# A change to a kernel

A Trainium2 kernel in Tile. Each change is traced through the code before it is run; then its result is given, and at the end why.

## The inputs

From the reference program:

~~~python
D_MODEL = 1024
BATCH = 1
SEQ = 512
DEPTH = 1
CHUNK = 64
CONV_CH = D_MODEL
CONV_WIDTH = 31
SG_WIDTH = D_MODEL
SG_HEADS = 8
SG_HEAD_DIM = SG_WIDTH // SG_HEADS
SG_BLOCK = 128
N_GROUPS = 4
EXPERTS_PER_GROUP = 8
N_EXPERTS = N_GROUPS * EXPERTS_PER_GROUP
TOP_K = 2
D_EXPERT = D_MODEL // 2
EXPERT_BLOCK = 256
IN_COLS = 2 * CONV_CH + 2 * SG_WIDTH + 2 * D_MODEL
EPS = 1e-6
kernel_name = "hybrid_conformer_gmlp_hmoe_block"
_drawn_inputs = setup_inputs
def setup_inputs(seed: int = 0) -> dict:
    key = jax.random.key(seed)
    ks = jax.random.split(key, 28)
    L, D = DEPTH, D_MODEL
    nrm = lambda k, shape, s: jax.random.normal(k, shape, jnp.float32) * s
    return {
        "x": nrm(ks[0], (BATCH, SEQ, D), 1.0),
        "norm_mix_g": 1.0 + nrm(ks[1], (L, D), 0.02),
        "w_in": nrm(ks[2], (L, D, IN_COLS), D ** -0.5),
        "b_in": nrm(ks[3], (L, IN_COLS), 0.02),
        "conv_w": nrm(ks[4], (L, CONV_WIDTH, CONV_CH), CONV_WIDTH ** -0.5),
        "conv_b": nrm(ks[5], (L, CONV_CH), 0.02),
        "conv_ln_g": 1.0 + nrm(ks[6], (L, CONV_CH), 0.02),
        "conv_ln_b": nrm(ks[7], (L, CONV_CH), 0.02),
        "w_conv_out": nrm(ks[8], (L, CONV_CH, D), CONV_CH ** -0.5),
        "b_conv_out": nrm(ks[9], (L, D), 0.02),
        "sg_ln_g": 1.0 + nrm(ks[10], (L, SG_WIDTH), 0.02),
        "sg_ln_b": nrm(ks[11], (L, SG_WIDTH), 0.02),
        "w_sg": nrm(ks[12], (L, SG_HEADS, SG_BLOCK, SG_BLOCK), SG_BLOCK ** -0.5),
        "b_sg": 1.0 + nrm(ks[13], (L, SG_HEADS, SG_BLOCK), 0.02),
        "w_sg_out": nrm(ks[14], (L, SG_WIDTH, D), SG_WIDTH ** -0.5),
        "b_sg_out": nrm(ks[15], (L, D), 0.02),
        "w_out": nrm(ks[16], (L, D, D), D ** -0.5),
        "b_out": nrm(ks[17], (L, D), 0.02),
        "norm_ffn_g": 1.0 + nrm(ks[18], (L, D), 0.02),
        "w_router_group": nrm(ks[19], (L, D, N_GROUPS), D ** -0.5),
        "b_router_group": nrm(ks[20], (L, N_GROUPS), 0.01),
        "w_router_expert": nrm(ks[21], (L, D, N_EXPERTS), D ** -0.5),
        "b_router_expert": nrm(ks[22], (L, N_EXPERTS), 0.01),
        "w_expert_gate": nrm(ks[23], (L, N_EXPERTS, D, D_EXPERT), D ** -0.5),
        "w_expert_up": nrm(ks[24], (L, N_EXPERTS, D, D_EXPERT), D ** -0.5),
        "w_expert_down": nrm(ks[25], (L, N_EXPERTS, D_EXPERT, D), D_EXPERT ** -0.5),
        "norm_final_g": 1.0 + nrm(ks[26], (D,), 0.02),
    }
def setup_inputs(seed=0):
    import zlib
    import numpy as np
    out = dict(_drawn_inputs(seed))
    spreads = {}
    factors = {'conv_ln_g': 17.69,
     'conv_ln_b': 19.413,
     'b_conv_out': 13.057,
     'sg_ln_g': 23.862,
     'sg_ln_b': 22.137,
     'b_sg': 21.276,
     'b_router_group': 34.952,
     'b_router_expert': 23.284,
     'norm_final_g': 7.834,
     'conv_b': 2.85,
     'b_sg_out': 8.0,
     'b_out': 7.282,
     'norm_ffn_g': 6.158}
    for name, (base, spread) in spreads.items():
        noise = np.random.default_rng([zlib.crc32(name.encode()), seed]).standard_normal(out[name].shape)
        drawn = base * np.exp(spread * noise) if base else spread * noise
        out[name] = __import__('jax').numpy.asarray(drawn.astype(out[name].dtype))
    for name, factor in factors.items():
        out[name] = (out[name] * factor).astype(out[name].dtype)
    return out
~~~

## The kernel

This version passes the check below. Parts that the changes do not touch are left out, as marked.

~~~python
from contextlib import ExitStack
import numpy as np
import concourse.bass as bass
import concourse.tile as tile
from concourse import mybir
F32 = mybir.dt.float32
FR = mybir.dt.float32r
I32 = mybir.dt.int32
F16 = mybir.dt.float16
AF = mybir.ActivationFunctionType
ALU = mybir.AluOpType
AX = mybir.AxisListType
PSUM = bass.MemoryType.PSUM
DRAM = bass.MemoryType.DRAM
T, D, NB, KT, H, CW = 512, 1024, 4, 8, 8, 31
NE, NG, EPG, DE = 32, 4, 8, 512
NCH = 36
NS, NBIG, DEEP = 2, 17, 2
ORDER = "sb" * 3 + "sbb" * 6 + "s" * 6
EPS = 1e-6
PAD = CW - 1
BIG = 1.0e30
(V_BA1, V_BA2, V_BU, V_BGB, V_BGA, V_BCO, V_BSO, V_CB, V_CG, V_CBB, V_SG, V_SB) = range(12)
R_GM, R_BV, R_GF, R_BO, R_GN, R_BS, R_BR = (0, 1024, 2048, 3072, 4096, 5120, 6144)
ROWS = 6144 + 36
def pack(x, norm_mix_g, w_in, b_in, conv_w, conv_b, conv_ln_g, conv_ln_b, w_conv_out, b_conv_out,
# ... lines 27 to 32 left out
    def proj(w):
        return w[0].reshape(KT, 128, 8, 128).transpose(2, 1, 0, 3)
    def chunk(t0, t1):
        return np.concatenate([t0, t1], axis=2).reshape(128, 2048)
# ... lines 37 to 49 left out
    cw = a["conv_w"][0].reshape(CW, 8, 128).transpose(2, 1, 0).reshape(128, 8 * CW)
    wr = np.concatenate([a["w_router_group"][0], a["w_router_expert"][0]], axis=1)
    wr = wr.reshape(KT, 128, 36).transpose(1, 0, 2).reshape(128, KT * 36)
    cst = np.concatenate([np.stack(vs).transpose(2, 0, 1).reshape(128, 96), cw, wr], axis=1)
    rows = np.concatenate([a["norm_mix_g"][0], bi[3].reshape(-1), a["norm_ffn_g"][0], a["b_out"][0],
                           a["norm_final_g"], a["b_sg"][0].reshape(-1), a["b_router_group"][0],
                           a["b_router_expert"][0]])[None]
    wsg = a["w_sg"][0].transpose(2, 0, 1).reshape(128, 1024)
    gu = np.stack([a["w_expert_gate"][0], a["w_expert_up"][0]], axis=1).reshape(NE, 2, 2, 4, 128, DE)
    gu = gu.transpose(0, 2, 4, 1, 3, 5).reshape(NE, 2, 128, 4096)
    dn = a["w_expert_down"][0].reshape(NE, 1, 4, 128, D).transpose(0, 1, 3, 2, 4).reshape(NE, 1, 128, 4096)
    wexp = np.concatenate([gu, dn], axis=1)
    return {"x": a["x"][0], "wmix": np.stack(ch), "cst": cst, "rows": rows, "wsg": wsg, "wexp": wexp}
def body(tc, nc, d, out, dbg=None):
    es = ExitStack()
    pe, act, dve, pool, sp = nc.tensor, nc.scalar, nc.vector, nc.gpsimd, nc.sync
    dbg = dbg or {}
    x, wmix, cst, rows, wsg, wexp = (d[k] for k in ("x", "wmix", "cst", "rows", "wsg", "wexp"))
    def mk(name, bufs=1, **k):
        return es.enter_context(tc.tile_pool(name=name, bufs=bufs, **k))
    keep = mk("keep")
    mp, mq = ExitStack(), ExitStack()
    big = mq.enter_context(tc.tile_pool(name="big", bufs=3))
    wsp = mq.enter_context(tc.tile_pool(name="wsp", bufs=3))
    stg = mq.enter_context(tc.tile_pool(name="stg", bufs=2))
    tmp = mp.enter_context(tc.tile_pool(name="tmp", bufs=2, side="right"))
    ddr = mk("ddr", space=DRAM)
    es.enter_context(tc.manual_schedule())
    h2d = ddr.tile([T, D], F32, name="h2d")
    yd = ddr.tile([2 * T, D], F32, name="yd")
    ident = keep.tile([128, 128], F32, name="ident")
    cs = keep.tile([128, 96 + 8 * CW + KT * 36], F32, name="cs")
    eps = keep.tile([128, 1], F32, name="eps")
    vec = lambda v, j: cs[:, v * 8 + j:v * 8 + j + 1]
    cw = lambda j, t: cs[:, 96 + j * CW + t:96 + j * CW + t + 1]
    wr = cs[:, 96 + 8 * CW:].rearrange("p (k c) -> p k c", k=KT)
    def rowb(c0, n):
        return bass.AP(tensor=rows.tensor, offset=rows.offset + c0, ap=[[0, 128], [1, n]])
    def rsqrt(dst, v, tmp, scale=1.0):
        act.activation(dst, v, AF.Sqrt, bias=eps, scale=scale)
        dve.tensor_scalar(tmp, v, scale, EPS, ALU.mult, ALU.add)
        dve.reciprocal(dst, dst)
        dve.scalar_tensor_tensor(tmp, dst, -0.5, tmp, ALU.mult, ALU.mult)
        dve.tensor_tensor(tmp, tmp, dst, ALU.mult)
        dve.scalar_tensor_tensor(dst, tmp, 1.5, dst, ALU.add, ALU.mult)
    ps = mk("ps", 6, space=PSUM)
    ps2 = mk("ps2", 2, space=PSUM)
    def acc():
        return ps.tile([128, 512], F32, name="acc", tag="acc")
    def aux():
        return ps2.tile([128, 512], F32, name="aux", tag="aux")
    F, HI, LO = {}, {}, {}
    def stage(i):
        if i < NCH:
            F[i] = stg.tile([128, 2048], F32, name=f"f{i}", tag="f")
            sp.dma_start(F[i], wmix[i])
    def split_into(i, src, np_, he=None):
        HI[i] = wsp.tile([128, 2048], FR, name=f"hi{i}", tag="hi")
        LO[i] = wsp.tile([128, 2048], FR, name=f"lo{i}", tag="lo")
        if he is None:
            act.activation(HI[i], src, AF.Copy)
        else:
            he.tensor_copy(HI[i], src)
        n = 2048 - np_
# ... lines 114 to 116 left out
        if np_:
            pool.tensor_tensor(LO[i][:, n:], src[:, n:], h[:, n:], ALU.subtract)
    def split(i, np_=1024, he=None):
        if i < NCH:
            split_into(i, F[i], np_, he)
    def w3(i):
        r = lambda t: t.rearrange("p (k c) -> p k c", k=KT)
        return r(HI[i]), r(LO[i])
    xs = big.tile([128, NB, D], F32, name="xs", tag="st")
    gr = tmp.tile([1, D], F32, name="gr", tag="wg", bufs=1)
# ... lines 127 to 135 left out
    vali = keep.tile([128, 8], F32, name="vali")
    slot = keep.tile([128, 128], F32, name="slot")
    i8 = keep.tile([128, 8], F32, name="i8")
    for t_, pat, base, mul in ((vali, [[128, 8]], 1, 1), (slot, [[1, 128]], 0, 0), (i8, [[1, 8]], 0, 0)):
        pool.iota(t_, pattern=pat, base=base, channel_multiplier=mul, allow_small_or_imprecise_dtypes=True)
    dve.tensor_scalar(ident, slot, 1.0, vali[:, 0:1], ALU.add, ALU.is_equal)
    desc = keep.tile([128, NE], F32, name="desc")
    pool.iota(desc, pattern=[[-1, NE]], base=NE, channel_multiplier=0, allow_small_or_imprecise_dtypes=True)
    dve.tensor_scalar(desc, desc, 1.0 / 64, None, ALU.mult)
    kre, kce, hf01 = (keep.tile([128, n], F32, name=q) for q, n in (("kre", NE), ("kce", 2), ("hf01", 1)))
# ... lines 146 to 151 left out
    ones = keep.tile([128, 128], F32, name="ones")
    pool.memset(ones, 1.0)
    gp = [aux(), aux()]
    for hf in range(2):
        pe.matmul(gp[hf], ones[:1], gr[:, hf * 512:hf * 512 + 512], start=True, stop=True)
    tri16 = keep.tile([128, 128], F16, name="tri16")
    ones16 = keep.tile([128, 128], F16, name="ones16")
    ecol = keep.tile([NE, 128], F16, name="ecol")
# ... lines 160 to 162 left out
    st = tmp.tile([128, 3 * NB + 1], F32, name="st1", tag="st1", bufs=1)
    act.activation(st[:, 3 * NB:], eps, AF.Sqrt)
    hT = big.tile([128, 2, KT, T], FR, name="hT", tag="st")
    cv = big.tile([128, 2, KT, T], F32, name="cv", tag="st")
    cA, cY = cv[:, 0], cv[:, 1]
    def evac_hl(hi, lo, p):
        act.activation(hi, p, AF.Copy)
        dve.tensor_tensor(lo, p, hi.bitcast(F32), ALU.subtract)
    def head_a(b):
        sq = tmp.tile([128, D], F32, name="sq", tag="bv", bufs=1)
        act.activation(sq, xs[:, b], AF.Square, accum_out=st[:, b:b + 1])
        rsqrt(st[:, NB + b:NB + b + 1], st[:, b:b + 1], st[:, 2 * NB + b:2 * NB + b + 1], 1.0 / D)
    def head_s(b):
        for hf in range(2):
            xx = xs[:, b, hf * 512:hf * 512 + 512]
            dve.scalar_tensor_tensor(xx, xx, st[:, NB + b:NB + b + 1], gp[hf], ALU.mult, ALU.mult)
    def head_b(b):
        for hf in range(2):
            p = acc()
            for k in range(4):
                kk = hf * 4 + k
                pe.transpose(p[:, k * 128:(k + 1) * 128], xs[:, b, kk * 128:(kk + 1) * 128], ident)
            pv = p.rearrange("p (k t) -> p k t", k=4)
            evac_hl(hT[:, 0, hf * 4:hf * 4 + 4, b * 128:(b + 1) * 128],
                    hT[:, 1, hf * 4:hf * 4 + 4, b * 128:(b + 1) * 128], pv)
# ... lines 188 to 191 left out
    head_s(1)
    split(0, 1024, pool)
    head_b(1)
    head_a(2)
# ... lines 196 to 199 left out
    SC = {}
    brb = keep.tile([128, 36], F32, name="brb")
    gfp = keep.tile([128, 8], F32, name="gfp")
    def spatial_load():
        sp.dma_start(brb, rowb(R_BR, 36))
        sp.dma_start(gfp, bass.AP(tensor=rows.tensor, offset=rows.offset + R_GF, ap=[[1, 128], [128, 8]]))
        dve.tensor_tensor(wr, wr, gfp.unsqueeze(2).to_broadcast([128, KT, 36]), ALU.mult)
        SC["wg"] = tmp.tile([128, H, 128], F32, name="wg", tag="wg", bufs=1)
        sp.dma_start(SC["wg"], wsg.rearrange("p (h q) -> p h q", h=H))
        pool.memset(SC["wg"][64:128, :, 0:64], 0.0)
        SC["bv"] = tmp.tile([128, D], F32, name="bv", tag="bv", bufs=1)
        sp.dma_start(SC["bv"], rowb(R_BV, D))
        SC["TT"] = tmp.tile([128, H, 128], F32, name="TT", tag="TT", bufs=1)
        sp.dma_start(SC["TT"], rowb(R_BS, D).rearrange("p (h q) -> p h q", h=H))
    def spatial():
        wg, TT = SC["wg"], SC["TT"]
        for hf in range(2):
            p = aux()
            pe.matmul(p, ones, wg[:, hf * 4:hf * 4 + 4], start=True, stop=True)
            for k in range(4):
                h = hf * 4 + k
                dve.scalar_tensor_tensor(TT[:, h], p[:, k * 128:(k + 1) * 128], vec(V_SB, h), TT[:, h],
                                         ALU.mult, ALU.add)
    bg, BI = [], [0]
    def run_bg(n):
        for _ in range(n):
            live = [q for q in bg if q]
            if not live:
                return
            i = BI[0] % min(len(live), 2)
            live[i].pop(0)()
            BI[0] += 1
    bgp = []
    def run_bgp(n):
        for _ in range(min(n, len(bgp))):
            bgp.pop(0)()
    def taps_pool(j):
        def tap(s_):
            def f():
                q = tmp.tile([128, T], F32, name="q", tag="sgt")
                t = PAD - s_
                if s_ == 0:
                    act.activation(cY[:, j], cA[:, j], AF.Identity, scale=cw(j, t), bias=vec(V_CB, j))
                else:
                    act.activation(q[:, s_:], cA[:, j, :T - s_], AF.Copy, scale=cw(j, t))
                    pool.tensor_tensor(cY[:, j, s_:], cY[:, j, s_:], q[:, s_:], ALU.add)
            return f
        for t in range(CW):
            bgp.append(tap(t))
    def taps(j):
        def tap(s_):
            def f():
                t = PAD - s_
                if s_ == 0:
                    dve.tensor_scalar(cY[:, j], cA[:, j], cw(j, t), vec(V_CB, j), ALU.mult, ALU.add)
                else:
                    dve.scalar_tensor_tensor(cY[:, j, s_:], cA[:, j, :T - s_], cw(j, t), cY[:, j, s_:],
                                             ALU.mult, ALU.add)
            return f
        bg.append([tap(t) for t in range(CW)])
    def mm_feat(p, hi, lo, mv):
        n = 0
        for k in range(KT):
            for w, m in ((hi, 0), (hi, 1), (lo, 0)):
                pe.matmul(p, w[:, k], mv[:, m, k], start=n == 0, stop=n == 3 * KT - 1)
                n += 1
    def mm_tok(p, hi, lo, mv, b):
        n = 0
        bs = slice(b * 128, (b + 1) * 128)
        for k in range(KT):
            for w, m in ((hi, 0), (lo, 0), (hi, 1)):
                pe.matmul(p[:, :256], mv[:, m, k, bs], w[:, k], start=n == 0, stop=n == 3 * KT - 1)
                n += 1
    def pre(i):
        split(i + 2, 1024 if i < 1 else 2048)
        stage(i + 4)
    def unit_a(i):
        j = i
        hi, lo = w3(i)
        p1, p2 = acc(), acc()
        if i == 0:
            def part(b, n, w, m):
                bs = slice(b * 256, (b + 1) * 256)
                for p, c in ((p1, 0), (p2, 128)):
                    for k in range(KT):
                        pe.matmul(p[:, bs], w[:, k, c:c + 128], hT[:, m, k, bs], start=n + k == 0,
                                  stop=n == 2 and k == KT - 1)
            for b in range(2):
                part(b, 0, hi, 0)
# ... lines 289 to 294 left out
            pre(i)
        else:
            pre(i)
            mm_feat(p1, hi[:, :, :128], lo[:, :, :128], hT)
            mm_feat(p2, hi[:, :, 128:], lo[:, :, 128:], hT)
        run_bg(14)
        run_bgp(5)
        sg = tmp.tile([128, T], F32, name="sg", tag="sg")
        act.activation(sg, p2, AF.Sigmoid, bias=vec(V_BA2, j))
        dve.scalar_tensor_tensor(cA[:, j], p1, vec(V_BA1, j), sg, ALU.add, ALU.mult)
        taps(j) if j > 1 else taps_pool(j)
        if i == 0:
            stage(3)
        if i == 1:
            spatial_load()
        if i == 6:
            spatial()
    V = keep.tile([128, NB, D], F32, name="V", tag="X")
    vst = tmp.tile([128, NB, 2, 6], F32, name="vst", tag="vst", bufs=1)
    vmv = tmp.tile([128, NB, 2], F32, name="vmv", tag="vmv", bufs=1)
    vrs = tmp.tile([128, 2, NB], F32, name="vrs", tag="vrs", bufs=1)
    def unit_v(i):
        c = i - 8
        hi, lo = w3(i)
        pre(i)
        for b in range(NB):
            p = acc()
            mm_tok(p, hi, lo, hT, b)
            run_bg(2)
            run_bgp(1)
            vv = V[:, b, c * 256:(c + 1) * 256]
            dve.tensor_tensor(vv, p[:, :256], SC["bv"][:, c * 256:(c + 1) * 256], ALU.add)
            act.activation(vv, vv, AF.Gelu)
            if c % 2:
                dve.bn_stats(vst[:, b, c // 2], V[:, b, (c // 2) * 512:(c // 2) * 512 + 512])
        if c == 3:
            for b in range(NB):
                dve.bn_aggr(vmv[:, b], vst[:, b])
            rsqrt(vrs[:, 0], vmv[:, :, 1], vrs[:, 1])
            for b in range(NB):
                dve.tensor_scalar(V[:, b], V[:, b], vmv[:, b, 0:1], vrs[:, 0, b:b + 1], ALU.subtract, ALU.mult)
    def evac_s(hl, j, s):
        act.activation(hl[:, 0, j], s, AF.Copy)
        dve.tensor_tensor(hl[:, 1, j], s, hl[:, 0, j].bitcast(F32), ALU.subtract)
    S = {}
    UU = {}
    def unit_u(i):
        hi, lo = w3(i)
        pre(i)
        if i == 12:
            S["s"] = big.tile([128, 2, KT, T], FR, name="sT", tag="st")
        for q in range(2):
# ... lines 347 to 351 left out
            u = tmp.tile([128, T], F32, name="u", tag="sg")
# ... lines 353 to 356 left out
    def unit_s(i):
        for q in range(2):
# ... lines 359 to 363 left out
            s1 = tmp.tile([128, NB, 128], F32, name="s1", tag="s1")
# ... lines 365 to 370 left out
    SG = {}
    def unit_g(i, vb):
        hi, lo = w3(i)
        pre(i)
        for q in range(2):
            j = ((i - 16) % 8 // 2) * 2 + q
            p = acc()
            mm_feat(p, hi[:, :, q * 128:q * 128 + 128], lo[:, :, q * 128:q * 128 + 128], hT)
            if i == 16 and q == 0:
                unit_s(15)
            run_bg(8)
            SG[j] = tmp.tile([128, T], F32, name="sgt", tag="sgt")
            act.activation(SG[j], p, AF.Sigmoid, bias=vec(vb, j))
    def unit_yb(i):
# ... lines 385 to 388 left out
        if i == 17:
            S["mB"] = keep.tile([128, KT, T], F32, name="mB", tag="X")
# ... lines 391 to 396 left out
    def unit_ya(i):
        hi, lo = w3(i)
        pre(i)
        if i == 25:
            S["m"] = big.tile([128, 2, KT, T], FR, name="mT", tag="st")
        for q in range(2):
# ... lines 403 to 405 left out
            m = tmp.tile([128, T], F32, name="m", tag="s1")
# ... lines 407 to 409 left out
    def colsum(src):
        p = aux()
        for k in range(KT):
            g = 32 * (k % 4)
            pe.matmul(p[g:g + 32], ones[:, :32], src[:, k], start=k < 4, stop=k >= 4, skip_group_check=True)
        q = tmp.tile([128, T], F32, name="cs", tag="s1")
        act.activation(q, p, AF.Copy, scale=1.0 / 32)
        return q
    def colsum2(q):
        p = aux()
        pe.matmul(p, ones, q, start=True, stop=True)
        return p
    def conv_ln_mean():
        run_bg(1000)
        run_bgp(100)
        S["q"] = colsum(cY)
    def conv_ln_d():
        p = colsum2(S["q"])
        for k in range(KT):
            dve.scalar_tensor_tensor(cY[:, k], p, -1.0 / D, cY[:, k], ALU.mult, ALU.add)
            act.activation(cA[:, k], cY[:, k], AF.Square)
    def conv_ln_var():
        S["q"] = colsum(cA)
    def conv_ln_z():
        p = colsum2(S["q"])
        r = tmp.tile([128, 2, T], F32, name="crs", tag="bv", bufs=1)
        rsqrt(r[:, 0], p, r[:, 1], 1.0 / D)
        for k in range(KT):
            dve.tensor_tensor(cY[:, k], cY[:, k], r[:, 0], ALU.mult)
            act.activation(cY[:, k], cY[:, k], AF.Silu, bias=vec(V_CBB, k), scale=vec(V_CG, k))
    def conv_ln_out():
        S["y"] = big.tile([128, 2, KT, T], FR, name="yT", tag="st")
        for k in range(KT):
            evac_s(S["y"], k, cY[:, k])
# ... lines 444 to 460 left out
    def dump(name, t):
        if name in dbg:
            sp.dma_start(dbg[name], t)
    mp.close()
    m1 = es.enter_context(tc.tile_pool(name="m1", bufs=1, side="right", reuse_waits="tile"))
    X2 = keep.tile([128, NB, D], F32, name="X2", tag="X")
    rbo = m1.tile([128, D], F32, name="rbo", tag="rbo")
# ... lines 468 to 474 left out
    scr = m1.tile([128, D], F32, name="scr", tag="rbo")
    cused = [0]
    def kt_(shape, name, dt=F32):
        n = int(np.prod(shape)) * (1 if dt == F16 else 2)
        c = cused[0]
        if c + n > 2 * (96 + 8 * CW):
            return keep.tile([128] + shape, dt, name=name)
        cused[0] += n
        v = cs[:, c // 2:(c + n) // 2]
        v = v if dt == F32 else v.bitcast(dt)
        names = "abcd"[:len(shape)]
        return v.rearrange(f"p ({' '.join(names)}) -> p {' '.join(names)}", **dict(zip(names, shape)))
    def bc(t, n):
        return t.unsqueeze(len(t.shape)).to_broadcast(list(t.shape) + [n])
    ss, sr, LG = kt_([NB, 4], "ss"), kt_([3, NB], "sr"), kt_([NB, 36], "LG")
    gmx, V8, rk = kt_([NB], "gmx"), kt_([NB, 8], "V8"), kt_([8], "rk")
    A = kt_([2, NB, NE], "A", F16)
# ... lines 492 to 497 left out
    def out_mm(c, b):
        hi, lo = w3(32 + c)
        p = acc()
        mm_tok(p, hi, lo, S["m"], b)
        xx = X2[:, b, c * 256:(c + 1) * 256]
        dve.tensor_tensor(xx, p[:, :256], xx, ALU.add)
        act.activation(p[:, 256:], xx, AF.Square, accum_out=ss[:, b, c:c + 1])
    xTs = {}
    def out_tr(c, b):
        p = aux()
        for k in range(2):
            pe.transpose(p[:, k * 128:(k + 1) * 128], X2[:, b, (2 * c + k) * 128:(2 * c + k + 1) * 128], ident)
        xTs[c, b] = xT = m1.tile([128, 256], F32, name="x2T", tag=("xh", "xl")[(b + c) % 2])
        act.activation(xT, p[:, :256], AF.Copy)
    def out_logits(c, b):
        xT = xTs[c, b]
        for k in range(2):
            pe.matmul(lgp[:, b * 36:b * 36 + 36], xT[:, k * 128:(k + 1) * 128], wr[:, 2 * c + k],
                      start=(c, b, k) == (0, 0, 0), stop=c == 3 and k == 1, skip_group_check=True)
    def scratch(b):
        o = 512 * (b % 2)
        t = [scr[:, o + q * NE:o + q * NE + NE] for q in range(4)]
        ov = scr[:, o + 128:o + 128 + NE].bitcast(F16).rearrange("p (j e) -> p j e", j=2)
        oh = scr[:, o + 256:o + 384].bitcast(F16).rearrange("p (j e) -> p j e", j=2)
        return t, ov, oh
    def route_norm(b):
        bs = slice(b, b + 1)
        dve.tensor_reduce(sr[:, 0, bs], ss[:, b], AX.X, ALU.add)
        rsqrt(sr[:, 1, bs], sr[:, 0, bs], sr[:, 2, bs], 1.0 / D)
    def route_sel(b):
        bs = slice(b, b + 1)
        t, ov, oh = scratch(b)
# ... lines 530 to 551 left out
    def route_rank(b):
        t, ov, oh = scratch(b)
        p = acc()
        pe.matmul(p[:, :NE], tri16, S16[:, b], start=True, stop=False)
        pe.matmul(p[:, :NE], ones16, P16[:, b], start=False, stop=True)
        for j in range(2):
            r = rk[:, j * NB + b:j * NB + b + 1]
            dve.scalar_tensor_tensor(t[3], A[:, j, b], 1.0, p[:, :NE], ALU.mult, ALU.mult, accum_out=r)
        for j in range(2):
            r = rk[:, j * NB + b:j * NB + b + 1]
            dve.tensor_scalar(oh[:, j], slot, r, None, ALU.is_equal)
    def route_tab(b):
        t, ov, oh = scratch(b)
        for j in range(2):
            pe.matmul(tab[:, :NS], oh[:, j], ov[:, j, :NS], start=b + j == 0, stop=b + j == NB, skip_group_check=True)
            pe.matmul(tabT, ov[:, j], oh[:, j], start=False, stop=b + j == NB, skip_group_check=True)
    def h2_out(b):
        h2[b] = m1.tile([128, D], F32, name=f"h2{b}", tag="ysb", bufs=2)
        act.activation(h2[b], X2[:, b], AF.Copy, scale=sr[:, 1, b:b + 1])
        pool.dma_start(h2d[b * 128:(b + 1) * 128], h2[b])
    steps = [(0, b) for b in range(NB)] + [(c, b) for b in range(NB) for c in (1, 2, 3)]
    pre(32)
    for n, (c, b) in enumerate(steps):
        out_mm(c, b)
        if c == 0 and b == NB - 1:
            split(35, 2048)
        for lag, f in ((1, out_tr), (2, out_logits)):
            if n >= lag:
                f(*steps[n - lag])
        for lag, f in ((1, route_norm), (2, h2_out), (2, route_sel), (4, route_rank), (5, route_tab)):
            if n >= lag and steps[n - lag][0] == 3:
                f(steps[n - lag][1])
    mq.close()
    m2 = es.enter_context(tc.tile_pool(name="m2", bufs=1, reuse_waits="tile"))
    cap = [128] * NS + [min(128, 2 * T // (r - NS + 1)) for r in range(NS, NE)]
    order, bs_, ss_ = list(range(NS)), list(range(NS, NBIG)), list(range(NBIG, NE))
    for c in ORDER:
        order.append((bs_ if c == "b" else ss_).pop(0))
    loads = [(0, 0), (0, 1), (1, 0), (1, 1), (0, 2), (1, 2), (2, 0), (2, 1)]
    for n in range(3, NE):
        loads += [(n, 0), (n, 1), (n - 1, 2)]
    loads.append((NE - 1, 2))
    SLOTS = (0, 1, 4, 5, 8, 6, 7, 2, 3)
    NSLOT = len(SLOTS)
    W, EV, nld = {}, {}, [0]
    def wtile(k):
        return m2.tile([128, 4096], F32, name=f"w{k}", tag=f"w{SLOTS[k % NSLOT]}")
    W0 = {k: wtile(k) for k in sorted(range(NSLOT), key=lambda k: SLOTS[k]) if SLOTS[k] < 8}
    XG = [m2.tile([128, D], F32, name=f"xg{q}", tag=f"xg{q}") for q in range(2)]
    pads = [m2.tile([128, DE], F32, name=f"pad{q}", tag=q) for q in ("sg", "h")]
    for q in ("hh", "hl"):
        m2.tile([128, DE], F32, name=f"room{q}", tag=q)
    W0.update({k: wtile(k) for k in range(NSLOT) if SLOTS[k] == 8})
    inflight = []
    after = mybir.DependencyInfo(mybir.DependencyClass.Sync, mybir.DependencyReason.DATA)
    def throttle(ins):
        inflight.append(ins)
        if len(inflight) > DEEP:
            tc.add_manual_dep(ins.ins, inflight[-1 - DEEP].ins.name, after, reason="loads in turn")
    def piece():
        k = nld[0]
        if k >= len(loads):
            return
        nld[0] += 1
        n, q = loads[k]
        W[n, q] = W0.pop(k) if k in W0 else wtile(k)
        r = order[n]
        if r < NS:
            throttle(sp.dma_start(W[n, q], wexp[r, q]))
            return
        if r not in EV:
            EV[r] = nc.values_load(eid[0:1, r:r + 1], engines=(mybir.EngineType.SP,), min_val=0, max_val=NE - 1,
                                   skip_runtime_bounds_check_because="an expert's number")
        throttle(sp.dma_start(W[n, q], wexp[bass.ds(EV[r], 1), q].rearrange("o p c -> p (o c)")))
    for _ in range(6):
        piece()
    out_tr(*steps[-1])
    out_logits(*steps[-2])
    route_norm(NB - 1)
    out_logits(*steps[-1])
    h2_out(NB - 1)
    route_rank(NB - 2)
    route_tab(NB - 2)
    for q in range(2):
        pool.memset(XG[q], 0.0)
    route_sel(NB - 1)
    route_rank(NB - 1)
    route_tab(NB - 1)
    fill = [0, 0]
    def sm(shape):
        n = int(np.prod(shape))
        q = 0 if fill[0] + n <= DE else 1
        v = pads[q][:, fill[q]:fill[q] + n]
        fill[q] += n
        if len(shape) > 1:
            names = "abcd"[:len(shape)]
            v = v.rearrange(f"p ({' '.join(names)}) -> p {' '.join(names)}", **dict(zip(names, shape)))
        return v
    def slots(p, n, gi_, si_):
        tb = sm([3, n])
        dve.tensor_scalar(tb[:, 0], p, 0.0, 8192.0, ALU.is_equal, ALU.mult)
        dve.scalar_tensor_tensor(tb[:, 1], p, -1.0, tb[:, 0], ALU.add, ALU.add)
        dve.tensor_scalar(tb[:, 2], tb[:, 1], float(T), -float(T), ALU.is_ge, ALU.mult)
        dve.tensor_tensor(gi_, tb[:, 1], tb[:, 2], ALU.add)
        if si_ is not None:
            dve.tensor_copy(si_, tb[:, 1])
        return tb[:, 1]
    gi, si = kt_([NE], "gi", I32), kt_([NE], "si", I32)
    eid = kt_([NE], "eid", I32)
    def gather(n):
        if n >= NE:
            return
        r = order[n]
        m = cap[r]
        pool.indirect_dma_start(out=XG[n % len(XG)][:m], out_offset=None, in_=h2d,
                                in_offset=bass.IndirectOffsetOnAxis(ap=gi[:m, r:r + 1], axis=0),
                                bounds_check=T - 1, oob_is_err=False)
    slots(tab[:, :NS], NS, gi[:, :NS], si[:, :NS])
    gather(0)
    gather(1)
    pc = acc()
    pe.matmul(pc[:, :NE], ones16, P16[:, NB - 1], start=True, stop=False)
    pe.matmul(pc[:, :NE], ones16, S16[:, NB - 1], start=False, stop=True)
    pe.matmul(pc[:NE, 64:65], P16[:, NB - 1], ones16[:, :1], start=False, stop=False, skip_group_check=True)
    pe.matmul(pc[:NE, 64:65], S16[:, NB - 1], ones16[:, :1], start=False, stop=True, skip_group_check=True)
    krow, kcol, kr = sm([NE]), sm([1]), sm([1])
    dve.tensor_tensor(krow, pc[:, :NE], kre, ALU.add)
    dve.tensor_tensor(kcol[:NE], pc[:NE, 64:65], kce[:NE, 0:1], ALU.add)
    kg = sm([NE])
    dve.scalar_tensor_tensor(kg[:NE], krow[:NE], kcol[:NE], ones[:NE, :NE], ALU.is_gt, ALU.mult, accum_out=kr[:NE])
    Pm = sm([NE // 2]).bitcast(F16)[:NE]
    dve.tensor_scalar(Pm, slot[:NE, :NE], kr[:NE], None, ALU.is_equal)
    pq = acc()
    pe.matmul(pq[:, :NE], ecol, Pm, start=True, stop=True)
    dve.tensor_scalar(eid, pq[:, :NE], -1.0, None, ALU.add)
    tT = sm([2, 64]).rearrange("p a b -> p (a b)").bitcast(F16).rearrange("p (q s) -> p q s", q=2)[:NE]
    act.activation(tT[:, 0], tabT, AF.Copy)
    for q in range(2):
        dve.tensor_copy(tT[:, 1, q * 64:q * 64 + 64], tabT[:, :64])
    pt = acc()
    pe.matmul(pt[:, :NBIG], tT[:, 0], Pm[:, :NBIG], start=True, stop=True)
    pe.matmul(pt[:, NBIG:NE], tT[:, 1], Pm[:, NBIG:], start=True, stop=True)
    tb1 = slots(pt[:, NS:NE], NE - NS, gi[:, NS:], None)
    dve.tensor_copy(si[:, NS:NBIG], tb1[:, :NBIG - NS])
    dve.tensor_scalar(si[:, NBIG:], tb1[:, NBIG - NS:], 2.0, hf01, ALU.mult, ALU.add)
    mx, over = kt_([1], "mx"), kt_([1], "over", I32)
    dve.tensor_reduce(mx, pc[:, :NE], AX.X, ALU.max)
    dve.tensor_scalar(over, mx, 128.0, None, ALU.is_gt)
    XG += [m1.tile([128, D], F32, name=f"xg{2 + q}", tag=t) for q, t in enumerate(("gfb", "rbo"))]
    for q in (2, 3):
        pool.memset(XG[q], 0.0)
        gather(q)
    E, XT = {}, {}
    def x_tr(n):
        if n >= NE:
            return
        m = 128 if order[n] < NBIG else 64
        xg = XG[n % len(XG)]
        XT[n] = xT = m1.tile([128, KT, m], F32, name="xT", tag=("xh", "xl")[n % 2])
        nb = m * KT // 512
        kb = KT // nb
        for hf in range(nb):
            p = aux()
            for k in range(kb):
                kk = hf * kb + k
                pe.transpose(p[:, k * m:(k + 1) * m], xg[:m, kk * 128:(kk + 1) * 128], ident[:m, :m])
            pv = p.rearrange("p (k t) -> p k t", k=kb)
            ks = slice(hf * kb, hf * kb + kb)
            dve.tensor_tensor(xT[:, ks], pv, bc(gfp[:, ks], m), ALU.mult)
        gather(n + len(XG))
    def up(n, c):
        small = order[n] >= NBIG
        if c == 0:
            E[n] = {}
            p = acc()
            E[n]["g"], E[n]["u"] = (p[64:128], p[:64]) if small else (p, acc())
        w = W[n, c].rearrange("p (q k f) -> p q k f", q=2, k=4)
        for kk in range(4):
            kt = c * 4 + kk
            for q in range(2):
                pe.matmul(E[n]["gu"[q]], XT[n][:, kt], w[:, q, kk], start=kt == 0, stop=kt == KT - 1,
                          skip_group_check=True)
    def glu(n):
        m = 128 if order[n] < NBIG else 64
        s_ = m2.tile([128, DE], F32, name="sg", tag="sg")[:m]
        act.activation(s_, E[n]["g"], AF.Silu)
        E[n]["h"] = h = m2.tile([128, DE], F32, name="h", tag="h")[:m]
        dve.tensor_tensor(h, s_, E[n]["u"], ALU.mult)
    def h_tr(n):
        m = 128 if order[n] < NBIG else 64
        p = acc()
        for k in range(4):
            pe.transpose(p[:, k * m:(k + 1) * m], E[n]["h"][:, k * 128:(k + 1) * 128], ident[:m, :m])
        hh = m2.tile([128, 4, m], F32, name="hh", tag="hh")
        act.activation(hh, p[:, :4 * m].rearrange("p (k t) -> p k t", k=4), AF.Copy)
        E[n]["hT"] = hh
    ydh = yd.rearrange("t (h c) -> (t h) c", h=2)
    def down(n):
        small = order[n] >= NBIG
        p = acc()
        y = [p[:64], p[64:]] if small else [p, acc()]
        w = W[n, 2].rearrange("p (k f) -> p k f", k=4)
        for kt in range(4):
            for hf in range(2):
                pe.matmul(y[hf], E[n]["hT"][:, kt], w[:, kt, hf * 512:hf * 512 + 512], start=kt == 0, stop=kt == 3,
                          skip_group_check=True)
        ysb = m1.tile([128, 512 if small else D], F32, name="ysb", tag="ysb", bufs=2)
        if small:
            dve.tensor_copy(ysb, p)
        else:
            act.activation(ysb[:, :512], y[0], AF.Copy)
            dve.tensor_copy(ysb[:, 512:], y[1])
        r = order[n]
        m = 128 if small else cap[r]
        pool.indirect_dma_start(out=ydh if small else yd,
                                out_offset=bass.IndirectOffsetOnAxis(ap=si[:m, r:r + 1], axis=0),
                                in_=ysb[:m], in_offset=None, bounds_check=(4 if small else 2) * T - 1, oob_is_err=False)
    for _ in range(NSLOT - 6):
        piece()
    x_tr(0)
    for n in range(NE):
        for c in range(2):
            up(n, c)
            piece()
        glu(n)
        x_tr(n + 1)
        if n:
            down(n - 1)
            piece()
        h_tr(n)
    down(NE - 1)
    def overflow():
        fill[:] = [0, 0]
        pads[:] = [m2.tile([128, DE], F32, name=f"opad{q}", tag=q) for q in ("sg", "h")]
        pn = acc()
        for b in range(NB):
            pe.matmul(pn[:NE, :128], S16[:, b], ones16, start=b == 0, stop=b == NB - 1)
        n16 = m2.tile([128, 2, 128], F16, name="n16", tag="hl")
        nv = n16[:NE, 0]
        dve.tensor_scalar(nv, pn[:NE, :128], 128.0, None, ALU.is_gt)
        for c in (256.0, 384.0):
            dve.scalar_tensor_tensor(nv, pn[:NE, :128], c, nv, ALU.is_gt, ALU.add)
        pb = acc()
        pe.matmul(pb[:, :NE + 1], nv, tri16[:NE, :NE + 1], start=True, stop=True)
        base = sm([NE + 1])
        dve.tensor_copy(base, pb[:, :NE + 1])
        rb, rm, ob, t8 = sm([8]), sm([8]), sm([8]), sm([8])
        dve.tensor_scalar(rb, rk, 128.0, None, ALU.is_ge)
        for c in (256.0, 384.0):
            dve.scalar_tensor_tensor(rb, rk, c, rb, ALU.is_ge, ALU.add)
        dve.scalar_tensor_tensor(rm, rb, -128.0, rk, ALU.mult, ALU.add)
        Aq = A.rearrange("p j b e -> p (j b) e")
        pa = sm([8, NE])
        dve.tensor_tensor(pa, Aq, base[:, :NE].unsqueeze(1).to_broadcast([128, 8, NE]), ALU.mult)
        dve.tensor_reduce(ob, pa, AX.X, ALU.add)
        dve.scalar_tensor_tensor(ob, rb, -1.0, ob, ALU.add, ALU.add)
        dve.tensor_scalar(t8, rb, 0.0, -1000.0, ALU.is_equal, ALU.mult)
        dve.tensor_tensor(ob, ob, t8, ALU.add)
        oh2 = m2.tile([128, 8, 128], F16, name="oh2", tag="hh")
        dve.tensor_tensor(oh2, slot.unsqueeze(1).to_broadcast([128, 8, 128]), bc(rm, 128), ALU.is_equal)
        ov2 = n16[:, 1, :64].rearrange("p (q i) -> p q i", q=8)
        o2 = sm([8, 8])
        dve.tensor_tensor(o2, i8.unsqueeze(1).to_broadcast([128, 8, 8]), bc(ob, 8), ALU.is_equal)
        dve.tensor_tensor(ov2, o2, bc(vali, 8), ALU.mult)
        p2 = acc()
        for q in range(8):
            pe.matmul(p2[:, :8], oh2[:, q], ov2[:, q], start=q == 0, stop=q == 7)
        gi2, si2 = kt_([8], "gi2", I32), kt_([8], "si2", I32)
# ... lines 820 to 830 left out
        NR = NE * 384
        def wload(t, q, i):
            pool.indirect_dma_start(out=t, out_offset=None, in_=wrows,
                                    in_offset=bass.IndirectOffsetOnAxis(ap=wi[:, q, i:i + 1], axis=0),
                                    bounds_check=NR - 1, oob_is_err=False)
        for i in range(7):
            wp = [m2.tile([128, 4096], F32, name=f"wo{q}", tag=f"w{3 * (i % 3) + q}") for q in range(3)]
# ... lines 838 to 840 left out
            pool.indirect_dma_start(out=xg, out_offset=None, in_=h2d,
                                    in_offset=bass.IndirectOffsetOnAxis(ap=gi2[:, i:i + 1], axis=0),
                                    bounds_check=T - 1, oob_is_err=False)
            xT = m1.tile([128, KT, 128], F32, name="xTo", tag="xh")
            for hf in range(2):
                p = aux()
                for k in range(4):
                    kk = hf * 4 + k
                    pe.transpose(p[:, k * 128:(k + 1) * 128], xg[:, kk * 128:(kk + 1) * 128], ident)
                ks = slice(hf * 4, hf * 4 + 4)
                dve.tensor_tensor(xT[:, ks], p.rearrange("p (k t) -> p k t", k=4), bc(gfp[:, ks], 128), ALU.mult)
            pg = [acc(), acc()]
            for q in range(2):
                for k in range(KT):
                    wv = wp[k // 4].rearrange("p (q k f) -> p q k f", q=2, k=4)
                    pe.matmul(pg[q], xT[:, k], wv[:, q, k % 4], start=k == 0, stop=k == KT - 1)
            h = m2.tile([128, DE], F32, name="ho", tag="h")
            act.activation(h, pg[0], AF.Silu)
            dve.tensor_tensor(h, h, pg[1], ALU.mult)
            p = acc()
            for k in range(4):
                pe.transpose(p[:, k * 128:(k + 1) * 128], h[:, k * 128:(k + 1) * 128], ident)
            hT_ = m2.tile([128, 4, 128], F32, name="hTo", tag="hh")
            dve.tensor_copy(hT_.rearrange("p k t -> p (k t)"), p)
            ysb = m1.tile([128, D], F32, name="yso", tag="ysb", bufs=2)
            wv = wp[2].rearrange("p (k f) -> p k f", k=4)
            for hf in range(2):
                y = acc()
                for k in range(4):
                    pe.matmul(y, hT_[:, k], wv[:, k, hf * 512:hf * 512 + 512], start=k == 0, stop=k == 3)
                act.activation(ysb[:, hf * 512:hf * 512 + 512], y, AF.Copy)
            pool.indirect_dma_start(out=yd, out_offset=bass.IndirectOffsetOnAxis(ap=si2[:, i:i + 1], axis=0),
                                    in_=ysb, in_offset=None, bounds_check=2 * T - 1, oob_is_err=False)
    rv = nc.values_load(over[0:1, 0:1], min_val=0, max_val=1, skip_runtime_bounds_check_because="a flag")
    with tc.If(rv > 0):
        overflow()
    wt = kt_([4, NB], "wt")
    ge, gs = kt_([NB, NG], "ge"), kt_([NB], "gs")
    dve.tensor_tensor(ge, LG[:, :, :NG], bc(gmx, NG), ALU.subtract)
    act.activation(ge, ge, AF.Exp)
    dve.tensor_reduce(gs, ge, AX.X, ALU.add)
    dve.reciprocal(gs, gs)
    dve.tensor_tensor(wt[:, 0], V8[:, :, 1], V8[:, :, 0], ALU.subtract)
    act.activation(wt[:, 0], wt[:, 0], AF.Exp)
    dve.tensor_scalar(wt[:, 1], wt[:, 0], 1.0, None, ALU.add)
    dve.reciprocal(wt[:, 1], wt[:, 1])
    dve.tensor_tensor(wt[:, 2], wt[:, 1], gs, ALU.mult)
    dve.tensor_tensor(wt[:, 3], wt[:, 2], wt[:, 0], ALU.mult)
    gnb = m2.tile([128, D], F32, name="gnb", tag="w2")
    sp.dma_start(gnb, rowb(R_GN, D))
    Y = [m2.tile([128, NB, D], F32, name=f"Y{j}", tag=f"w{j}") for j in range(2)]
    for b in range(NB):
        for j in range(2):
            sp.dma_start(Y[j][:, b], yd[j * T + b * 128:j * T + (b + 1) * 128])
    fs = kt_([3, NB], "fs")
    for b in range(NB):
        for j in range(2):
            dve.scalar_tensor_tensor(X2[:, b], Y[j][:, b], wt[:, 2 + j, b:b + 1], X2[:, b], ALU.mult, ALU.add)
        act.activation(Y[0][:, b], X2[:, b], AF.Square, accum_out=fs[:, 0, b:b + 1])
        rsqrt(fs[:, 1, b:b + 1], fs[:, 0, b:b + 1], fs[:, 2, b:b + 1], 1.0 / D)
        dve.scalar_tensor_tensor(X2[:, b], X2[:, b], fs[:, 1, b:b + 1], gnb, ALU.mult, ALU.mult)
        act.dma_start(out[b * 128:(b + 1) * 128], X2[:, b])
    es.close()
def build(tc, nc, d, o, **k):
    body(tc, nc, d, o["out"], dbg=o)
def kernel(**inputs):
    import concourse.bacc as bacc
    from concourse.bass_utils import run_bass_kernel_spmd
    arrays = {k: np.ascontiguousarray(v) for k, v in pack(**inputs).items()}
    nc = bacc.Bacc("TRN2", target_bir_lowering=False, num_devices=1)
    d = {k: nc.dram_tensor(f"in_{k}", v.shape, mybir.dt.from_np(v.dtype), kind="ExternalInput").ap()
         for k, v in arrays.items()}
    out = nc.dram_tensor("out", [T, D], F32, kind="ExternalOutput").ap()
    with tile.TileContext(nc) as tc:
        body(tc, nc, d, out)
    r = run_bass_kernel_spmd(nc, [{f"in_{k}": v for k, v in arrays.items()}], core_ids=[0])
    return r.results[0]["out"].reshape(1, T, D)
~~~

## The check

Each version is built for the chip and then run in the instruction-level simulator with its race detector on. The run must end, and the outputs must be finite and agree with the reference within bounds. A version can fail by a data race, a semaphore race, a deadlock, NaN or inf, wrong values, a read of memory that it has not written, or a refusal by the build. The simulator fills memory that was never written with NaN and refuses most reads of bytes that still belong to an earlier tile. Tile gives a tile its slot at its first write; tiles of one tag take their slots in the order in which the code first writes them, while other ready work may be reordered; a deadlock over slots is found when the kernel is built. The race detector takes semaphore waits and drains, with what follows from them, as order. Queue order serves between TensorE's matmuls and transposes, except in the row-tile case below; on another engine it does not order a compute instruction's write after an earlier compute instruction's read, whatever the distance. It also counts as data races, when nothing orders them, two engines on one PSUM bank and 32-partition quadrant, reads included; two matmuls from different row tiles of one tiling mode into one bank and quadrant; and two Pool instructions in which different Q7 cores both read or both write the same 16 partitions, the cores being counted from each operand's start partition. A wait on an engine's compute instruction covers its earlier compute instructions. Most reads of SBUF or PSUM bytes last written under another tensor's name are refused, padding included.

## Change 1, to the kernel above

~~~diff
--- before.py
+++ after.py
@@ -77,6 +77,7 @@
     es.enter_context(tc.manual_schedule())
     h2d = ddr.tile([T, D], F32, name="h2d")
     yd = ddr.tile([2 * T, D], F32, name="yd")
+    yo = ddr.tile([2 * T, D], F32, name="yo")
     ident = keep.tile([128, 128], F32, name="ident")
     cs = keep.tile([128, 96 + 8 * CW + KT * 36], F32, name="cs")
     eps = keep.tile([128, 1], F32, name="eps")
@@ -220,6 +221,8 @@
                 h = hf * 4 + k
                 dve.scalar_tensor_tensor(TT[:, h], p[:, k * 128:(k + 1) * 128], vec(V_SB, h), TT[:, h],
                                          ALU.mult, ALU.add)
+    def zero_rows(t, z):
+        sp.dma_start(t.rearrange("(p r) (h c) -> p (r h) c", p=128, h=2), z.unsqueeze(1).to_broadcast([128, 16, DE]))
     bg, BI = [], [0]
     def run_bg(n):
         for _ in range(n):
@@ -307,6 +310,10 @@
             stage(3)
         if i == 1:
             spatial_load()
+        if i == 3:
+            z = tmp.tile([128, DE], F32, name="z", tag="s1")
+            pool.memset(z, 0.0)
+            zero_rows(yd, z)
         if i == 6:
             spatial()
     V = keep.tile([128, NB, D], F32, name="V", tag="X")
@@ -590,7 +597,7 @@
     loads = [(0, 0), (0, 1), (1, 0), (1, 1), (0, 2), (1, 2), (2, 0), (2, 1)]
     for n in range(3, NE):
         loads += [(n, 0), (n, 1), (n - 1, 2)]
-    loads.append((NE - 1, 2))
+    loads = loads[:-6] + [("late", 0)] + loads[-6:] + [("Y", 0), ("Y", 1), (NE - 1, 2)]
     SLOTS = (0, 1, 4, 5, 8, 6, 7, 2, 3)
     NSLOT = len(SLOTS)
     W, EV, nld = {}, {}, [0]
@@ -615,6 +622,13 @@
         nld[0] += 1
         n, q = loads[k]
         W[n, q] = W0.pop(k) if k in W0 else wtile(k)
+        if n == "late":
+            late()
+            return
+        if n == "Y":
+            Y = W[n, q].rearrange("p (b c) -> p b c", b=NB)
+            sp.dma_start(Y, yd[q * T:q * T + T].rearrange("(b p) c -> p b c", p=128))
+            return
         r = order[n]
         if r < NS:
             throttle(sp.dma_start(W[n, q], wexp[r, q]))
@@ -622,7 +636,10 @@
         if r not in EV:
             EV[r] = nc.values_load(eid[0:1, r:r + 1], engines=(mybir.EngineType.SP,), min_val=0, max_val=NE - 1,
                                    skip_runtime_bounds_check_because="an expert's number")
-        throttle(sp.dma_start(W[n, q], wexp[bass.ds(EV[r], 1), q].rearrange("o p c -> p (o c)")))
+        parts = 2 if (n, q) == (NE - 1, 2) else 1
+        for z in range(parts):
+            zs = slice(z * 4096 // parts, (z + 1) * 4096 // parts)
+            throttle(sp.dma_start(W[n, q][:, zs], wexp[bass.ds(EV[r], 1), q, :, zs].rearrange("o p c -> p (o c)")))
     for _ in range(6):
         piece()
     out_tr(*steps[-1])
@@ -694,6 +711,10 @@
     tb1 = slots(pt[:, NS:NE], NE - NS, gi[:, NS:], None)
     dve.tensor_copy(si[:, NS:NBIG], tb1[:, :NBIG - NS])
     dve.tensor_scalar(si[:, NBIG:], tb1[:, NBIG - NS:], 2.0, hf01, ALU.mult, ALU.add)
+    sv = kt_([2, 2], "sv")
+    for q in range(2):
+        dve.tensor_scalar(sv[:, q, 0:1], tb1[:, order[NE - 2 + q] - NS:order[NE - 2 + q] - NS + 1], 1.0, None, ALU.mult)
+        dve.tensor_scalar(sv[:, q, 1:2], sv[:, q, 0:1], -float(T), None, ALU.add)
     mx, over = kt_([1], "mx"), kt_([1], "over", I32)
     dve.tensor_reduce(mx, pc[:, :NE], AX.X, ALU.max)
     dve.tensor_scalar(over, mx, 128.0, None, ALU.is_gt)
@@ -761,11 +782,64 @@
         else:
             act.activation(ysb[:, :512], y[0], AF.Copy)
             dve.tensor_copy(ysb[:, 512:], y[1])
+        if n >= NE - 2:
+            E[n]["y"] = ysb
+            return
         r = order[n]
         m = 128 if small else cap[r]
         pool.indirect_dma_start(out=ydh if small else yd,
                                 out_offset=bass.IndirectOffsetOnAxis(ap=si[:m, r:r + 1], axis=0),
                                 in_=ysb[:m], in_offset=None, bounds_check=(4 if small else 2) * T - 1, oob_is_err=False)
+    wt = kt_([4, NB], "wt")
+    ge, gs = kt_([NB, NG], "ge"), kt_([NB], "gs")
+    dve.tensor_tensor(ge, LG[:, :, :NG], bc(gmx, NG), ALU.subtract)
+    act.activation(ge, ge, AF.Exp)
+    dve.tensor_reduce(gs, ge, AX.X, ALU.add)
+    dve.reciprocal(gs, gs)
+    dve.tensor_tensor(wt[:, 0], V8[:, :, 1], V8[:, :, 0], ALU.subtract)
+    act.activation(wt[:, 0], wt[:, 0], AF.Exp)
+    dve.tensor_scalar(wt[:, 1], wt[:, 0], 1.0, None, ALU.add)
+    dve.reciprocal(wt[:, 1], wt[:, 1])
+    dve.tensor_tensor(wt[:, 2], wt[:, 1], gs, ALU.mult)
+    dve.tensor_tensor(wt[:, 3], wt[:, 2], wt[:, 0], ALU.mult)
+    fs = kt_([3, NB], "fs")
+    LT = {}
+    def late():
+        t = W["late", 0]
+        LT["gnb"] = t[:, :D]
+        sp.dma_start(LT["gnb"], rowb(R_GN, D))
+        LT["oh"] = t[:, D:2 * D].rearrange("p (q t) -> p q t", q=2)
+        LT["wr"] = t[:, 2 * D:3 * D].rearrange("p (j t) -> p j t", j=2)
+        LT["io"], LT["tm"] = t[:, 3 * D:3 * D + T], t[:, 3 * D + T:]
+        pool.iota(LT["io"], pattern=[[1, T]], base=0, channel_multiplier=0, allow_small_or_imprecise_dtypes=True)
+    def late_rows(j):
+        p = aux()
+        for b in range(NB):
+            dg = LT["tm"][:, b * 128:b * 128 + 128]
+            dve.tensor_scalar(dg, ident, wt[:, 2 + j, b:b + 1], None, ALU.mult)
+            pe.matmul(p[:, b * 128:b * 128 + 128], ones, dg, start=True, stop=True)
+        act.activation(LT["wr"][:, j], p, AF.Copy)
+    def late_oh(q):
+        oh = LT["oh"][:, q]
+        dve.scalar_tensor_tensor(oh, LT["io"], sv[:, q, 0:1], LT["wr"][:, 0], ALU.is_equal, ALU.mult)
+        dve.scalar_tensor_tensor(LT["tm"], LT["io"], sv[:, q, 1:2], LT["wr"][:, 1], ALU.is_equal, ALU.mult)
+        dve.tensor_tensor(oh, oh, LT["tm"], ALU.add)
+    def late_add(n, b):
+        oh = LT["oh"][:, n - NE + 2]
+        for hf in range(2):
+            p, h = acc(), slice(hf * 64, hf * 64 + 64)
+            pe.matmul(p, oh[h, b * 128:b * 128 + 128], E[n]["y"][h], start=True, stop=True)
+            xx = X2[:, b, hf * 512:hf * 512 + 512]
+            dve.tensor_tensor(xx, xx, p, ALU.add)
+    def y_add(Y, b):
+        for j in range(2):
+            yv = Y[j].rearrange("p (b c) -> p b c", b=NB)[:, b]
+            dve.scalar_tensor_tensor(X2[:, b], yv, wt[:, 2 + j, b:b + 1], X2[:, b], ALU.mult, ALU.add)
+    def finish(O, b):
+        act.activation(O[:, b], X2[:, b], AF.Square, accum_out=fs[:, 0, b:b + 1])
+        rsqrt(fs[:, 1, b:b + 1], fs[:, 0, b:b + 1], fs[:, 2, b:b + 1], 1.0 / D)
+        dve.scalar_tensor_tensor(O[:, b], X2[:, b], fs[:, 1, b:b + 1], LT["gnb"], ALU.mult, ALU.mult)
+        sp.dma_start(out[b * 128:(b + 1) * 128], O[:, b])
     for _ in range(NSLOT - 6):
         piece()
     x_tr(0)
@@ -779,8 +853,25 @@
             down(n - 1)
             piece()
         h_tr(n)
+        if n in (NE - 4, NE - 3):
+            late_rows(n - NE + 4)
+        if n == NE - 2:
+            late_oh(0)
+            late_oh(1)
+    Y = [W["Y", j] for j in range(2)]
+    for b in range(NB):
+        y_add(Y, b)
+    for b in range(NB):
+        late_add(NE - 2, b)
     down(NE - 1)
+    O = wtile(nld[0]).rearrange("p (b c) -> p b c", b=NB)
+    for b in range(NB):
+        late_add(NE - 1, b)
+        finish(O, b)
     def overflow():
+        z = m2.tile([128, DE], F32, name="z", tag="w0")
+        pool.memset(z, 0.0)
+        zero_rows(yo, z)
         fill[:] = [0, 0]
         pads[:] = [m2.tile([128, DE], F32, name=f"opad{q}", tag=q) for q in ("sg", "h")]
         pn = acc()
@@ -869,37 +960,21 @@
                 for k in range(4):
                     pe.matmul(y, hT_[:, k], wv[:, k, hf * 512:hf * 512 + 512], start=k == 0, stop=k == 3)
                 act.activation(ysb[:, hf * 512:hf * 512 + 512], y, AF.Copy)
-            pool.indirect_dma_start(out=yd, out_offset=bass.IndirectOffsetOnAxis(ap=si2[:, i:i + 1], axis=0),
+            pool.indirect_dma_start(out=yo, out_offset=bass.IndirectOffsetOnAxis(ap=si2[:, i:i + 1], axis=0),
                                     in_=ysb, in_offset=None, bounds_check=2 * T - 1, oob_is_err=False)
+        Yo = [m2.tile([128, 4096], F32, name=f"yo{j}", tag=f"w{j}") for j in range(2)]
+        Oo = m2.tile([128, 4096], F32, name="oo", tag="w2").rearrange("p (b c) -> p b c", b=NB)
+        gno = m2.tile([128, D], F32, name="gno", tag="w3")
+        LT["gnb"] = gno
+        sp.dma_start(gno, rowb(R_GN, D))
+        for j in range(2):
+            sp.dma_start(Yo[j].rearrange("p (b c) -> p b c", b=NB), yo[j * T:j * T + T].rearrange("(b p) c -> p b c", p=128))
+        for b in range(NB):
+            y_add(Yo, b)
+            finish(Oo, b)
     rv = nc.values_load(over[0:1, 0:1], min_val=0, max_val=1, skip_runtime_bounds_check_because="a flag")
     with tc.If(rv > 0):
         overflow()
-    wt = kt_([4, NB], "wt")
-    ge, gs = kt_([NB, NG], "ge"), kt_([NB], "gs")
-    dve.tensor_tensor(ge, LG[:, :, :NG], bc(gmx, NG), ALU.subtract)
-    act.activation(ge, ge, AF.Exp)
-    dve.tensor_reduce(gs, ge, AX.X, ALU.add)
-    dve.reciprocal(gs, gs)
-    dve.tensor_tensor(wt[:, 0], V8[:, :, 1], V8[:, :, 0], ALU.subtract)
-    act.activation(wt[:, 0], wt[:, 0], AF.Exp)
-    dve.tensor_scalar(wt[:, 1], wt[:, 0], 1.0, None, ALU.add)
-    dve.reciprocal(wt[:, 1], wt[:, 1])
-    dve.tensor_tensor(wt[:, 2], wt[:, 1], gs, ALU.mult)
-    dve.tensor_tensor(wt[:, 3], wt[:, 2], wt[:, 0], ALU.mult)
-    gnb = m2.tile([128, D], F32, name="gnb", tag="w2")
-    sp.dma_start(gnb, rowb(R_GN, D))
-    Y = [m2.tile([128, NB, D], F32, name=f"Y{j}", tag=f"w{j}") for j in range(2)]
-    for b in range(NB):
-        for j in range(2):
-            sp.dma_start(Y[j][:, b], yd[j * T + b * 128:j * T + (b + 1) * 128])
-    fs = kt_([3, NB], "fs")
-    for b in range(NB):
-        for j in range(2):
-            dve.scalar_tensor_tensor(X2[:, b], Y[j][:, b], wt[:, 2 + j, b:b + 1], X2[:, b], ALU.mult, ALU.add)
-        act.activation(Y[0][:, b], X2[:, b], AF.Square, accum_out=fs[:, 0, b:b + 1])
-        rsqrt(fs[:, 1, b:b + 1], fs[:, 0, b:b + 1], fs[:, 2, b:b + 1], 1.0 / D)
-        dve.scalar_tensor_tensor(X2[:, b], X2[:, b], fs[:, 1, b:b + 1], gnb, ALU.mult, ALU.mult)
-        act.dma_start(out[b * 128:(b + 1) * 128], X2[:, b])
     es.close()
 def build(tc, nc, d, o, **k):
     body(tc, nc, d, o["out"], dbg=o)
~~~

### Trace

**Step 1. The hunks in order.**
- `yo`: a third DRAM tile, [1024, 1024].
- `zero_rows`: an SP DMA from a broadcast [128, 16, 512] source into a DRAM tile.
- `unit_a`, i == 3: `z` in tag `s1`, a memset, and zeros into `yd`.
- `loads`: gains ("late", 0), ("Y", 0) and ("Y", 1), with (31, 2) moved behind them.
- `piece`: two new branches, and the last weight load cut in two.
- `sv`: four scalar columns from `tb1`.
- `down`: for n >= 30 it keeps `ysb` instead of scattering.
- `wt`, `ge`, `gs`, `fs`: moved ahead of the expert loop.
- `late*`, `y_add`, `finish`: new helpers over the "late" tile, `acc`, `aux` and X2.
- Expert loop and tail: calls of these, and `O = wtile(nld[0])`.
- `overflow`: zeroes and uses `yo`, then adds and finishes again. The old tail is gone.

**Step 2. `zero_rows(yd, z)`.** `yd` is [1024, 1024]. With p=128, r is 8 and h is 2, so the view is [128, 16, 512] with r step 1024 and h step 512, which merge into one step of 512. The source is `z.unsqueeze(1).to_broadcast([128, 16, DE])`, the same shape. A repeated source is allowed for a DMA. `pool.memset(z, 0.0)` writes all of `z` first. `z` has 512 floats, the size of `s1`, a NB×128 tile. This hunk is sound.

**Step 3. Length and indices of `loads`.** The head list has 8 entries and `range(3, NE)` adds 29 × 3 = 87, making 95. For n >= 3, (n,0) sits at 8 + 3(n-3) = 3n-1, (n,1) at 3n and (n-1,2) at 3n+1. `loads[:-6]` keeps 0 to 88. The new order is:
- 89 = ("late", 0)
- 90 = (30,0), 91 = (30,1), 92 = (29,2)
- 93 = (31,0), 94 = (31,1), 95 = (30,2)
- 96 = ("Y",0), 97 = ("Y",1), 98 = (31,2)

The total is 99.

**Step 4. When each piece is issued.** Six pieces and then `NSLOT - 6` = 3 come before the loop, k = 0 to 8.
- n=0: pieces 9 and 10.
- n=1: 11, 12, and 13 after `down(0)`.
- In general, 3n+8 follows `up(n,0)`, 3n+9 follows `up(n,1)` and 3n+10 follows `down(n-1)`.
- n=27: 89 ("late"), 90, 91.
- n=28: 92, 93, 94.
- n=29: 95, 96 ("Y",0), 97 ("Y",1).
- n=30: 98, that is (31,2), right after `up(30,0)`.

Later calls return at `if k >= len(loads)`, so `nld[0]` ends at 99.

**Step 5. Slots.** `SLOTS` has nine members and `wtile(k)` takes tag `w{SLOTS[k % NSLOT]}` in `m2`, which has `bufs=1`. Hence tile k needs the slot of tile k-9 to be released. A first trip: piece 9 follows tile 0, (0,0), read by `up(0,0)` just before. A middle trip, n=15: piece 53 follows tile 44 = (15,0), just read by `up(15,0)`. At n=27, piece 89 follows tile 80 = (27,0), finished too. Pieces 90 to 97 follow (27,1), (26,2), (28,0), (28,1), (27,2), (29,0), (29,1) and (28,2), and each has had its last read in the code. `O` is 99: 99 % 9 = 0, tag `w0`, after tile 90 = (30,0), whose reader `up(30,0)` is past.

**Step 6. Piece 98 over tile 89.** Is the "late" tile finished when (31,2) wants its slot? 98 % 9 = 8 and 89 % 9 = 8, so both are `w3`. `late()` takes `t = W["late", 0]` and hands out views: `gnb`, `oh`, `wr`, `io`, `tm`. Their accesses in the code after `late()` itself are:
- `late_rows(0)` at n=28 and `late_rows(1)` at n=29, before piece 98;
- `late_oh(0)` and `late_oh(1)` at the end of n=30, after piece 98;
- `late_add(30, b)` after the loop, reading `oh`;
- `late_add(31, b)` and `finish(O, b)` after `down(NE - 1)`, reading `oh` and `gnb`.

So the tile is in use to the very end, while its successor in the slot is first written by the halved DMA of `parts = 2`.

**Step 7. Does the order close into a cycle?** The DMA of (31,2) needs the release of the "late" tile, which depends on all its accessors. The last of these is `finish`, reading `LT["gnb"]`. It comes after `late_add(31, b)`, which takes `E[n]["y"][h]` from `down(31)`. `down(31)` reads `w = W[n, 2]`, the tile that the DMA was to fill. The ring is: load of (31,2), release of "late", `finish`, `late_add(31)`, `down(31)`, load of (31,2). With one buffer there is no second slot. Reordering of ready work cannot open it, since every link is data or slot ownership. The builder is able to see this.

**Step 8. Y against the scatters.** ("Y",0) is piece 96, after `up(29,1)`, and reads `yd[0:512]`. `down(28)` runs later in n=29 and `down(29)` in n=30; both are below NE-2 and still scatter into `yd`. ("Y",1) comes after `down(28)` but before `down(29)`. So those rows would be read as the zeros of step 2, and their contributions lost: a second fault, of values, that shows only in a run that gets that far.

**Step 9. Remaining places, briefly.** `sv` takes columns of `tb1` for order[30] and order[31]; `ORDER` ends in six "s", so both are small experts, and `tT[:, 1]` repeats the 64 slots in both partition halves, which matches `ysb`'s two halves in `late_add`. The two halves are different row tiles, but each has its own `acc()` bank. `iota` writes `io` before `late_oh` reads it, and `late_rows` writes `wr` and each used piece of `tm`. GpSimd touches no PSUM in the new code. `y_add`'s `Y` in the overflow path is a list of views of the right shape. The omitted part of `overflow` has no bearing on step 7.

**Step 10. Weighing.** The slot cycle of steps 6 and 7 is certain on every schedule and is met when the kernel is built. The stale Y rows would be wrong values only after that. The forecast is a deadlock over the slot `w3`.

Verdict before the run: it deadlocks (chance of passing: 3 in 100).

### Result

The version deadlocked.

~~~text
DeadlockException: Deadlock detected!
Tile w98_5898 (needed by I-5899, InstDMACopy from kernel.py::642) is waiting for a slot of tag 'w3' of pool 'm2' (bufs=1); all of that tag's slots are held by w89_5694.
If the tiles on a line above must be live at the same time, raise bufs= for their tag or give some of them another tag.
  line 989, in kernel: with tile.TileContext(nc) as tc:
~~~

## Trying a fix

Steps 6 and 7 found it: w98 is (31, 2), w89 the "late" tile, both tag 'w3', and I-5899 is the first half load. Placing "late" at 92 leaves it no successor. Step 8's early reads of yd are mended by holding "Y" pieces until down(29).

~~~diff
--- before.py
+++ after.py
@@ -598,5 +598,5 @@
     for n in range(3, NE):
         loads += [(n, 0), (n, 1), (n - 1, 2)]
-    loads = loads[:-6] + [("late", 0)] + loads[-6:] + [("Y", 0), ("Y", 1), (NE - 1, 2)]
+    loads = loads[:-3] + [("late", 0)] + loads[-3:] + [("Y", 0), ("Y", 1), (NE - 1, 2)]
     SLOTS = (0, 1, 4, 5, 8, 6, 7, 2, 3)
     NSLOT = len(SLOTS)
@@ -618,5 +618,5 @@
     def piece():
         k = nld[0]
-        if k >= len(loads):
+        if k >= len(loads) or (loads[k][0] == "Y" and "y" not in E.get(NE - 3, {})):
             return
         nld[0] += 1
@@ -783,6 +783,6 @@
             act.activation(ysb[:, :512], y[0], AF.Copy)
             dve.tensor_copy(ysb[:, 512:], y[1])
+        E[n]["y"] = ysb
         if n >= NE - 2:
-            E[n]["y"] = ysb
             return
         r = order[n]
~~~

"late" is issued after up(28, 0), before late_rows(0), and a successor would be tile 101, while O is 99. Pieces 96, 97 and 98 come after down(29), up(31, 0) and up(31, 1), still before down(31); their predecessors 87, 88 and 89 are read by then. Both Y reads follow every scatter. Remaining risks are the left-out overflow lines, the second write of out in that branch, and the small extra tile sv. Chance of passing: 77 in 100.

The patched version passed the check.

The pass confirms the move of "late" and the hold on "Y" together; neither hunk ran alone, so the stale-Y cure is not proven separately, and the patched version was not run on a chip. It cures the fault. The load of (31, 2) is now issued after `up(31, 1)`, not after `up(30, 0)`. "leaves it no successor" is false: `tag=f"w{3 * (i % 3) + q}"` in `overflow` reuses `w4`, after the last `finish` that reads "late".

## Why change 1 failed

No use of a tile in a single-buffered tag may depend on whatever fills the next tile of that tag. The tag comes from `SLOTS[k % NSLOT]`, so every ninth entry of `loads` meets the same slot. Before the change each entry was a weight tile whose readers did not depend on the next load into its slot, and `gnb` and `Y` were written after the expert loop.

The second fault has a rule of its own: a read of `yd` waits for the writes that the code has already made, not for later scatters. The old tail read `yd` after all of them.

On a chip. The build stops while the instructions are being ordered, so no program exists and nothing reaches a chip.

The trace in hindsight. The forecast was right: step 6 found the shared slot and step 7 closed the ring. The recounts hold: 99 entries, 3n+8 to 3n+10 for n from 1, tile 80 before 89, 90 before 99.

Step 9 is false in "`Y` in the overflow path is a list of views": `Yo` lists [128, 4096] tiles, and `y_add` makes the views.

Step 8's second fault stands in the code of change 1, though the build stopped before it could show. The patched version does not have it: its Y reads come after `down(29)`. Since no run had those early reads with the slot cycle gone, the results do not show what the check would have made of them.

To carry over. When an entry is inserted into a list of loads that rotates through single-buffered tags, compute which later entry takes the same tag and check that no use of the inserted tile depends on that later load. When the entry reads a buffer back, check also that every write it needs stands before it in the code.
